# A change to a kernel

A Trainium2 kernel in Tile. Each change is traced through the code before it is run; then its result is given, and at the end why.

## The inputs

From the reference program:

~~~python
D_MODEL = 1024
BATCH = 1
SEQ = 512
DEPTH = 1
N_META = 16
BLOCK = 128
LEAD_PAD = BLOCK - N_META
SB_HEAD_DIM = 64
SB_WIDTH = D_MODEL // 2
SB_HEADS = SB_WIDTH // SB_HEAD_DIM
HG_HEAD_DIM = 128
HG_WIDTH = D_MODEL - SB_WIDTH
HG_HEADS = HG_WIDTH // HG_HEAD_DIM
MIX_WIDTH = SB_WIDTH + HG_WIDTH
IN_SPLITS = [SB_WIDTH, SB_WIDTH, SB_WIDTH, HG_WIDTH, HG_WIDTH, HG_WIDTH, HG_WIDTH]
IN_PROJ_WIDTH = sum(IN_SPLITS)
N_GROUPS = 4
EXPERTS_PER_GROUP = 8
N_EXPERTS = N_GROUPS * EXPERTS_PER_GROUP
TOP_K_IN_GROUP = 2
EXPERT_FF = D_MODEL // 2
MOE_BLOCK = 128
EPS = 1e-6
CHUNK = 64
CONV_CH = D_MODEL
CONV_K = 31
D_INNER = 2 * D_MODEL
HEAD_DIM = 64
N_HEADS = D_INNER // HEAD_DIM
N_GROUPS_2 = 8
HEADS_PER_GROUP = N_HEADS // N_GROUPS_2
D_STATE = 128
SSM_CONV_K = 4
XBC_CH = D_INNER + 2 * N_GROUPS_2 * D_STATE
FFN_HIDDEN = ((8 * D_MODEL // 3 + 255) // 256) * 256
RMS_EPS = 1e-6
LN_EPS = 1e-5
OFF_Z = 2 * CONV_CH
OFF_XBC = OFF_Z + D_INNER
OFF_DT = OFF_XBC + XBC_CH
def setup_inputs(seed=0):
    out = dict(first_inputs(seed))
    for name, value in second_inputs(seed + 1).items():
        if name != "x":
            out[name + "_2"] = value
    return out
def setup_inputs(seed=0):
    import zlib
    import numpy as np
    out = dict(_drawn_inputs(seed))
    spreads = {}
    factors = {'b_router_group': 2.891,
     'b_router_expert': 4.405,
     'gate_b_2': 8.0,
     'glu_b_2': 5.987,
     'conv_dw_b_2': 3.212,
     'conv_ln_b_2': 6.348,
     'conv_pw_b_2': 3.91,
     'ssm_conv_b_2': 2.851}
    for name, (base, spread) in spreads.items():
        noise = np.random.default_rng([zlib.crc32(name.encode()), seed]).standard_normal(out[name].shape)
        drawn = base * np.exp(spread * noise) if base else spread * noise
        out[name] = jnp.asarray(drawn.astype(out[name].dtype))
    for name, factor in factors.items():
        out[name] = (out[name] * factor).astype(out[name].dtype)
    return out
~~~

## The kernel

This version passes the check below. Parts that the changes do not touch are left out, as marked.

~~~python
from contextlib import ExitStack, contextmanager, nullcontext
import concourse.bass as bass
import concourse.tile as tile
from concourse import mybir
from concourse._compat import with_exitstack
F32 = mybir.dt.float32
F32R = mybir.dt.float32r
BF16 = mybir.dt.bfloat16
I32 = mybir.dt.int32
U8 = mybir.dt.uint8
AF = mybir.ActivationFunctionType
OP = mybir.AluOpType
AX = mybir.AxisListType
PSUM = bass.MemoryType.PSUM
DRAM = bass.MemoryType.DRAM
P = 128
D = 1024
T = 512
NT = 4
KD = 8
NMETA = 16
NE = 32
FF = 512
CAP = 64
RA = 4
NB = 8
NC = 4
def dap(t, off, ap):
    return bass.AP(tensor=t.tensor, offset=t.offset + off, ap=ap)
class Ctx:
    pass
class Tags:
    def __init__(self, **pools):
        self.pools, self.n = pools, {}
    def tile(self, shape, dtype, name, tag, bufs=None):
        ps = self.pools[tag]
        i = self.n[tag] = self.n.get(tag, -1) + 1
        p = ps[i % len(ps)]
        return p.tile(shape, dtype, name=name, tag=tag, bufs=bufs or ps.count(p))
def make_consts(g):
    nc, cp = g.nc, g.const
    rel = cp.tile([P, P], F32, name="rel")
    nc.gpsimd.iota(rel, pattern=[[1, P]], base=0, channel_multiplier=-1,
                   allow_small_or_imprecise_dtypes=True)
    g.rel = rel
    def cmp(name, op, val=0.0, scale=None, dt=F32):
        t = cp.tile([P, P], dt, name=name)
        if scale is None:
            nc.vector.tensor_scalar(t, rel, val, None, op0=op)
        else:
            nc.vector.tensor_scalar(t, rel, val, scale, op0=op, op1=OP.mult)
        return t
    g.cmp = cmp
    g.ident = cmp("ident", OP.is_equal)
    g.eps = cp.tile([P, 1], F32, name="epsc")
    nc.vector.memset(g.eps, 1e-6)
    g.epsl = cp.tile([P, 1], F32, name="epslc")
    nc.vector.memset(g.epsl, 1e-5)
def more_consts(g):
# ... lines 60 to 62 left out
    g.ones = cp.tile([P, P], F32, name="ones")
    V.memset(g.ones, 1.0)
def rows128(a, nrow, off=0):
    return dap(a, off, [[P, nrow], [1, P]])
def ring_tile(g):
# ... lines 68 to 70 left out
    if g.ringb is not None:
# ... lines 72 to 79 left out
def split(g, w, shape, pool=None):
# ... lines 81 to 84 left out
    hv = hi.rearrange("p (k n) -> p k n", k=shape[0])
    lv = lo.rearrange("p (k n) -> p k n", k=shape[0])
# ... lines 87 to 90 left out
    nc.tensor.matmul(ps, ah, bh, start=first, stop=False)
    nc.tensor.matmul(ps, ah, bl, start=False, stop=False)
    nc.tensor.matmul(ps, al, bh, start=False, stop=last)
def gemm_feat(g, ws, xh, xl, evac):
    for c in range(2 * len(ws)):
        wh, wl = split(g, ws[c // 2][:, :, (c % 2) * P:(c % 2 + 1) * P], (KD, P))
        ps = g.psum.tile([P, 512], F32, name="psg", tag="t4", bufs=5)
        for k in range(KD):
            mm3(g.nc, ps, wh[:, k], wl[:, k], xh[:, k], xl[:, k], k == 0, k == KD - 1)
        evac(c, ps)
def to_feat(g, x, gain, xh, xl, xf=None):
    nc = g.nc
    for k in range(KD):
        ps = g.psum.tile([P, 512], F32, name="pst", tag="g")
        for c in range(NT):
            nc.tensor.transpose(ps[:, c * P:(c + 1) * P], x[:, c, k * P:(k + 1) * P], g.ident)
        gk = gain[:, k:k + 1] if gain is not None else 1.0
        if xh is not None:
            nc.scalar.activation(xh[:, k], ps, AF.Copy, scale=gk)
            nc.vector.scalar_tensor_tensor(xl[:, k], ps, gk, xh[:, k], op0=OP.mult, op1=OP.subtract)
        if xf is not None:
            nc.vector.tensor_copy(xf[:, k], ps)
def norm_chunk(g, pool, src, c, rows=P):
    nc = g.nc
    junk = pool.tile([P, D], F32, name="junk", tag="junk", bufs=1)
    ss = pool.tile([P, 1], F32, name="ss", tag="ss", bufs=4)
    nc.scalar.activation(junk[:rows], src, AF.Square, accum_out=ss[:rows])
    rt = pool.tile([P, 1], F32, name="rt", tag="rt", bufs=4)
    nc.scalar.activation(rt[:rows], ss[:rows], AF.Sqrt, bias=g.eps[:rows], scale=1.0 / D)
    rs = pool.tile([P, 1], F32, name="rs", tag="rs", bufs=4)
    nc.vector.reciprocal(rs[:rows], rt[:rows])
    return rs
@contextmanager
def in_order(g):
    te, tc = g.nc.tensor, g.tc
    saved = te.matmul, te.transpose
    def wrap(f):
        return lambda *a, **k: tc.keep_in_program_order(f(*a, **k))
    try:
        te.matmul, te.transpose = wrap(saved[0]), wrap(saved[1])
        yield
    finally:
        del te.matmul, te.transpose
def gemm_krow(g, src, nk, rowlen, xget, out_feat, evac, banks, tail=0, first=0, more=None, steps=False, kx=3):
    nc = g.nc
    kc = 2
    acc = []
    for tag in banks:
        if tag[0] == "2":
            t = g.psum.tile([P, 2, 512], F32, name="acc" + tag, tag=tag[1:], bufs=g.psum_z if tag == "2z" else 3)
            acc += [t[:, 0], t[:, 1]]
        else:
            acc.append(g.psum.tile([P, 512], F32, name="acc" + tag, tag=tag))
    def xsplit(k, pool, bufs):
        x = xget(k)
        xh = pool.tile([P, T], F32R, name="kxh", tag="kxh", bufs=bufs)
        xl = pool.tile([P, T], F32R, name="kxl", tag="kxl", bufs=bufs)
        nc.scalar.activation(xh, x, AF.Copy)
        nc.vector.tensor_tensor(xl, x, xh, op=OP.subtract)
        return xh, xl
    def mm(i, k, xs, ws):
        (xh, xl), (wh, wl) = xs, ws
        if out_feat:
            cs = slice(i * P, (i + 1) * P)
            mm3(nc, acc[i], wh[:, cs], wl[:, cs], xh, xl, k == 0, k == nk - 1)
        else:
            c, n = i // 2, i % 2
            cs, ns = slice(c * P, (c + 1) * P), slice(n * 512, n * 512 + 512)
            mm3(nc, acc[i], xh[:, cs], xl[:, cs], wh[:, ns], wl[:, ns], k == 0, k == nk - 1)
    held = []
    order = list(range(first, nk, kc)) + list(range(0, first, kc))
    n = 0
    for k0 in order:
        kt = min(kc, nk - k0)
        w = load_w(g, src, k0 * P, kt, rowlen, 0, 1024)
        for kk in range(kt):
            k = k0 + kk
            pool = more[0] if more is not None and nk - tail <= n < nk - tail + more[1] else None
            wh, wl = split(g, w[:, kk:kk + 1, :], (1, 1024), pool)
            ws = (wh[:, 0], wl[:, 0])
            xs = xsplit(k, pool or g.kx, more[1] if pool else kx)
# ... lines 172 to 177 left out
    if steps:
        with in_order(g):
            todo = []
            for i in range(8):
                for k, xs, ws in held:
                    mm(i, k, xs, ws)
                todo = [e for e in todo if next(e, False) is None]
                e = evac(i, acc[i])
                if next(e, False) is None:
                    todo.append(e)
            while todo:
                todo = [e for e in todo[::-1] if next(e, False) is None][::-1]
        return
    for i in range(8):
        for k, xs, ws in held:
            mm(i, k, xs, ws)
        if held:
            evac(i, acc[i])
    for i in range(8 if not held else 0):
        evac(i, acc[i])
def gemm_tok4(g, ws, xh, xl, evac):
    ps = [g.psum.tile([P, 512], F32, name="pst4", tag="t4", bufs=5) for _ in range(NT)]
    for i in range(KD // 2):
        wh, wl = split(g, ws[i // 2][:, 2 * (i % 2):2 * (i % 2) + 2, :], (2, 512))
        for c in range(NT):
            cs = slice(c * P, (c + 1) * P)
            for kk in range(2):
                k = 2 * i + kk
                mm3(g.nc, ps[c], xh[:, k, cs], xl[:, k, cs], wh[:, kk], wl[:, kk], k == 0, k == KD - 1)
    for c in range(NT):
        evac(c, ps[c])
def phase1(g, I, dbg):
    nc, tc = g.nc, g.tc
    V = nc.vector
    x_ap = I["x"]
    w_in = I["w_in"]
    WROW = 3584
    hpool = g.hst.enter_context(tc.tile_pool(name="hres", bufs=1, side="right"))
    x = hpool.tile([P, NT, D], F32, name="x")
    k_st = ExitStack()
    mixp = g.hst.enter_context(tc.tile_pool(name="mixp", bufs=1, side="right"))
    g.mixp = mixp
    mix = mixp.tile([P, 8, T], F32, name="mix", tag="mix")
    kp = k_st.enter_context(tc.tile_pool(name="p1k", bufs=1, side="right"))
    sbo = k_st.enter_context(tc.tile_pool(name="sbo", bufs=1, side="right"))
    xt_st = ExitStack()
    pa = xt_st.enter_context(tc.tile_pool(name="p1", bufs=1, side="right"))
    ps_st = ExitStack()
    psg = ps_st.enter_context(tc.tile_pool(name="ps1g", bufs=2, space=PSUM, side="right"))
    pst_st = ExitStack()
    g.psum = Tags(g=[psg, psg], ho=[psg], t4=[pst_st.enter_context(tc.tile_pool(name="ps1", bufs=1, space=PSUM))])
    hg_st = ExitStack()
    hgo = hg_st.enter_context(tc.tile_pool(name="hgo", bufs=1))
    xh = pa.tile([P, KD, T], F32R, name="xh")
    xl = pa.tile([P, KD, T], F32R, name="xl")
    xmT = pa.tile([P, KD, 32], F32, name="xmT")
    g.split = xt_st.enter_context(tc.tile_pool(name="split", bufs=2, side="right"))
    pt = xt_st.enter_context(tc.tile_pool(name="ptmp", bufs=1, side="right"))
    lb_st = ExitStack()
    lbp = lb_st.enter_context(tc.tile_pool(name="lbp", bufs=1, side="right"))
    lb = lbp.tile([P, 512], F32, name="lb")
    lb1 = lbp.tile([P, 512], F32, name="lb1")
    pn_st = ExitStack()
    pn = pn_st.enter_context(tc.tile_pool(name="p1n", bufs=1, side="right"))
    raw = pn.tile([P, P], F32, name="vec1_raw")
    V.memset(raw, 0.0)
    o_gmix, o_sb, o_hg, g.o_gffn = 0, 8, 12, 16
    raw0 = pn.tile([KD, P], F32, name="raw0")
    nc.scalar.dma_start(raw0, rows128(I["g_mix"], KD))
    wf = []
    for c in range(NT):
        nc.sync.dma_start(x[:, c], dap(x_ap, c * P * D, [[D, P], [1, D]]))
        if c % 2:
            wf.append(load_w(g, w_in, c // 2 * 4 * P, 4, WROW, 2048, 512))
    for o, (name, n) in ((0, ("g_mix", 8)), (8, ("sb_gain", 4)), (12, ("hg_gain", 4)), (16, ("g_ffn", 8))):
        nc.sync.dma_start(raw[o:o + n, :], rows128(I[name], n))
    rt0 = pn.tile([P, 1], F32, name="rt0")
    nc.scalar.activation(rt0, g.eps, AF.Sqrt)
    gm = pn.tile([P, D], F32, name="gm")
    for n in range(2):
        ps = g.psum.tile([P, 4, P], F32, name="pgn", tag="g")
        for k in range(4):
            r = o_gmix + 4 * n + k
            nc.tensor.matmul(ps[:, k], g.ident[:KD, r:r + 1].to_broadcast([KD, P]), raw0, start=True, stop=True)
        V.tensor_copy(gm[:, 512 * n:512 * n + 512], ps.rearrange("p k j -> p (k j)"))
    for c in range(NT):
        rs = norm_chunk(g, pn, x[:, c], c)
        xn = pn.tile([P, D], F32, name="xn", bufs=2)
        V.scalar_tensor_tensor(xn, x[:, c], rs, gm, op0=OP.mult, op1=OP.mult)
        for i in range(2):
            ps = g.psum.tile([P, 4, P], F32, name="pst", tag="t4", bufs=5)
# ... lines 269 to 275 left out
    def w_cols(c0):
        return [load_w(g, w_in, 0, KD, WROW, c0 + 256 * r, 256) for r in range(2)]
    vec = g.const.tile([P, P], F32, name="vec1")
    g.vec1 = vec
    ps = g.psum.tile([P, 512], F32, name="psv", tag="g")
    nc.tensor.transpose(ps[:, :P], raw, g.ident)
    V.tensor_copy(vec, ps[:, :P])
    xm = pn.tile([NMETA, D], F32, name="xm")
    nc.sync.dma_start(xm, I["meta_tokens"])
    lg = pn.tile([P, 2, 512], F32, name="lg")
    nc.sync.dma_start(lg, dap(I["lb_logits"], 0, [[0, P], [512, 2], [1, 512]]))
# ... lines 287 to 289 left out
    ps = g.psum.tile([P, 512], F32, name="pst", tag="g")
    for k in range(KD):
        nc.tensor.transpose(ps[:, k * NMETA:(k + 1) * NMETA], xm[:, k * P:(k + 1) * P], g.ident[:NMETA, :NMETA])
    V.tensor_copy(xmT[:, :, :NMETA], ps[:, :KD * NMETA].rearrange("p (k m) -> p k m", k=KD))
# ... lines 294 to 304 left out
    def ctile(name, dt=F32, shape=(P, P)):
        return kp.tile(list(shape), dt, name=name)
# ... lines 307 to 350 left out
    V.tensor_copy(mu, m)
    masks[0] = mu
    zb = kp.tile([1, P], BF16, name="zb")
    V.memset(zb, 0.0)
    pn_st.close()
    def meta_tok(ws):
        ps = g.psum.tile([P, 512], F32, name="psm", tag="t4", bufs=5)
        for r in range(2):
            for i in range(4):
                nc.tensor.matmul(ps[32 * i:32 * i + 32, :], xmT[:, 4 * r + i, :], ws[r][:, i],
                                 start=(r == 0), stop=(r == 1), tile_position=(0, 32 * i))
        s = pt.tile([P, 512], F32, name="mpart", tag="pt")
        V.tensor_copy(s, ps)
        ps = g.psum.tile([P, 512], F32, name="psm", tag="t4", bufs=5)
        nc.tensor.matmul(ps, r4, s, start=True, stop=True)
        return ps
    logf = hgo.tile([P, NT, 512], F32, name="logf")
    kin = hgo.tile([P, NT, 512], F32, name="kin")
    ih = hgo.tile([P, NT, 512], F32, name="ih")
    lfm, kim, ihm = (hgo.tile([NMETA, 512], F32, name=n) for n in ("lfm", "kim", "ihm"))
    vm = sbo.tile([P, 512], F32, name="vm")
    qT = sbo.tile([P, 4, T], F32, name="qT")
    kmT = sbo.tile([P, 4, 32], F32, name="kmT")
    xf = x.rearrange("p c d -> p (c d)")
    vt = xf[:, :2048].rearrange("p (c n) -> p c n", c=NT)
    kT = xf[:, 2048:].rearrange("p (c n) -> p c n", c=4)
    def f_evac(c, ps, rows=P):
        lf = logf[:, c] if rows == P else lfm
        kk = kin[:, c] if rows == P else kim
        nc.scalar.activation(lf, ps[:rows], AF.Sigmoid)
        nc.scalar.activation(kk, ps[:rows], AF.Sigmoid, scale=-1.0)
        V.tensor_mul(lf, lf, lb1[:rows])
        V.tensor_add(lf, lf, lb[:rows])
        V.tensor_mul(kk, kk, lb1[:rows])
    def silu_to(i):
        def evac(c, ps):
            s = pt.tile([P, 512], F32, name="sig", tag="pt")
            nc.scalar.activation(s, ps, AF.Sigmoid)
            V.tensor_mul(mix[:, i + c], ps, s)
        return evac
    gemm_tok4(g, wf, xh, xl, f_evac)
# ... lines 392 to 395 left out
    hw_ = xt_st.enter_context(tc.tile_pool(name="hgw", bufs=1, side="right"))
    def ht(tag, shape=(P, 512), bufs=1, dt=F32):
        return hw_.tile(list(shape), dt, name=tag, tag=tag, bufs=bufs)
    def head_norm(ps, sq, ones, scale, gain, idx):
        nc.scalar.activation(sq, ps, AF.Square)
        pm = g.psum.tile([P, 512], F32, name="psn", tag="g")
        nc.tensor.matmul(pm, ones, sq, start=True, stop=True)
        nc.scalar.activation(sq, pm, AF.Ln, bias=g.eps, scale=scale)
        nc.scalar.activation(sq, sq, AF.Exp, scale=-0.5)
        V.scalar_tensor_tensor(mix[:, idx], ps, gain, sq, op0=OP.mult, op1=OP.mult)
    def hg_heads(hh):
        H = []
        for h in hh:
            q = Ctx()
            q.hs, q.hq = slice(h * P, (h + 1) * P), mix[:, 4 + h]
            ps = g.psum.tile([P, 512], F32, name="psb", tag="g")
# ... lines 412 to 415 left out
            ps = g.psum.tile([P, 512], F32, name="psk", tag="g")
# ... lines 417 to 428 left out
        def level(q, b, lh, rh):
            pl = g.psum.tile([P, NT, P], F32, name="psl", tag="g")
# ... lines 431 to 457 left out
            nc.scalar.activation(U, dif, AF.Exp, scale=-1.0)
            nc.scalar.activation(dif, dif, AF.Exp)
            nc.gpsimd.tensor_tensor(U, U, q.kt, op=OP.mult)
            V.tensor_tensor(dif, dif, q.hq, op=OP.mult)
            level(q, 0, U, dif)
        for h, q in zip(hh, H):
            ps = g.psum.tile([P, 3, P], F32, name="pss", tag="g")
            for c in range(3):
                nc.tensor.matmul(ps[:, c], trisl, logf[:, c, q.hs], start=True, stop=True)
            kd = ht("kd", (P, 3, P))
            nc.scalar.activation(kd, ps, AF.Exp)
            nc.gpsimd.tensor_tensor(kd, kd, kin[:, :3, q.hs], op=OP.mult)
            pv = g.psum.tile([P, NT, P], F32, name="pkv", tag="g")
            nc.tensor.matmul(pv[:, 3, :], kim[:, q.hs], ihm[:, q.hs], start=True, stop=True)
            for c in range(3):
                nc.tensor.matmul(pv[:, c, :], kd[:, c], ih[:, c, q.hs], start=True, stop=True)
            S = ht("S", (P, NT, P))
            V.tensor_copy(S[:, 0], pv[:, 3])
            for c in range(3):
                V.scalar_tensor_tensor(S[:, c + 1], S[:, c], q.eb[:, c:c + 1], pv[:, c], op0=OP.mult, op1=OP.add)
            o = g.psum.tile([P, 512], F32, name="oh", tag="ho")
            for c in range(NT):
                cs = slice(c * P, (c + 1) * P)
                nc.tensor.matmul(o[:, cs], ih[:, c, q.hs], q.sc[:, c], start=True, stop=False)
                nc.tensor.matmul(o[:, cs], S[:, c], q.qb[:, cs], start=False, stop=True)
            head_norm(o, ht("sq"), g.ones, 1.0 / P, vec[:, o_hg + h:o_hg + h + 1], 4 + h)
            nc.gpsimd.tensor_tensor(mix[:, 4 + h], mix[:, 4 + h], mix[:, h], op=OP.mult)
    def v_proj():
        w = w_rows(1024)
        gemm_tok4(g, w, xh, xl, lambda c, ps: V.tensor_copy(vt[:, c], ps))
        V.tensor_copy(vm, meta_tok(w))
    def k_proj():
        w = w_cols(512)
        gemm_feat(g, w, xh, xl, lambda c, ps: V.tensor_copy(kT[:, c], ps))
        ps = g.psum.tile([P, 4, 32], F32, name="psm", tag="t4", bufs=5)
        for c in range(4):
            for k in range(KD):
                nc.tensor.matmul(ps[:, c], w[c // 2][:, k, (c % 2) * P:(c % 2 + 1) * P], xmT[:, k],
                                 start=(k == 0), stop=(k == KD - 1))
        V.tensor_copy(kmT, ps)
    def q_proj():
        gemm_feat(g, w_cols(0), xh, xl, lambda c, ps: nc.scalar.activation(qT[:, c], ps, AF.Copy, scale=0.125))
    def softplus(z, out, tmp):
        nc.scalar.activation(tmp, z, AF.Abs)
        nc.scalar.activation(tmp, tmp, AF.Exp, scale=-1.0)
        nc.scalar.activation(tmp, tmp, AF.Ln, bias=1.0)
        V.scalar_tensor_tensor(out, z, 0.0, tmp, op0=OP.max, op1=OP.add)
    def sb_pair(hp):
        run = runs = None
        def parts(name, x, n):
            if n < 256:
                return (x,)
            pool = sp_ if name == "s" else sq_
            hi = pool.tile([P, 2, 512], F32R, name=name + "h", bufs=2)
            lo = pool.tile([P, 2, 512], F32R, name=name + "l", bufs=2)
            V.tensor_copy(hi[:, :, :n], x[:, :, :n])
            (V if name == "s" else nc.gpsimd).tensor_tensor(lo[:, :, :n], x[:, :, :n], hi[:, :, :n], op=OP.subtract)
            return hi, lo
        def minus(zz, name, xs, a, n, last):
            ms = {("tri", 1): ntri, ("tri", 2): ntr, ("ones", 1): nones, ("ones", 2): nor}
            for i, x in enumerate(xs):
                nc.tensor.matmul(zz, ms[name, len(xs)], x[:, a, :n], start=False,
                                 stop=(last and i == len(xs) - 1), skip_group_check=True)
# ... lines 521 to 530 stand in the diff
            tmp = sp_.tile([P, 2, 512], F32, name="sbt", tag="sbt", bufs=2)
            spt = sp_.tile([P, 2, 512], F32, name="spt", tag="spt", bufs=4)
            softplus(z[:, :, :N], spt[:, :, :N], tmp[:, :, :N])
            dg = spt[:, :, :P]
            nc.gpsimd.affine_select(out=dg, in_=dg, pattern=[[0, 2], [1, P]], compare_op=OP.is_gt,
# ... lines 536 to 544 stand in the diff
            nc.gpsimd.affine_select(out=dg, in_=dg, pattern=[[0, 2], [1, P]], compare_op=OP.is_gt,
                                    fill=0.0, base=0, channel_multiplier=-1)
            if run is not None:
                nc.gpsimd.tensor_tensor(spt[:, :, P:N], spt[:, :, P:N], run[:, :, :N - P], op=OP.add)
            run, runs = spt, (sums if run is None else parts("r", spt, N))
            for a in range(2):
                h = 2 * hp + a
                nc.tensor.matmul(o[64 * a:64 * a + 64, P * j:], vt[:, j, 64 * h:64 * h + 64], wt[:, a, :N],
                                 start=False, stop=False, skip_group_check=True, tile_position=(0, 64 * a))
        zm = g.psum.tile([P, 512], F32, name="zm", tag="g")
        for a in range(2):
            nc.tensor.matmul(zm[32 * a:32 * a + 32, :], kmT[64 * a:64 * a + 64, hp, :],
                             qT[64 * a:64 * a + 64, hp, :], start=True, stop=False, skip_group_check=True,
                             tile_position=(64 * a, 32 * a))
        tmp, spm, wm = (sq_.tile([P, 512], F32, name=n) for n in ("mt", "spm", "wm"))
        softplus(zm[:64], spm[:64], tmp[:64])
        nc.tensor.matmul(zm[:64], ntri32[:64, :64], spm[:64], start=False, stop=False, skip_group_check=True)
        for a in range(2):
            for i, r in enumerate(runs):
# ... lines 564 to 566 left out
        for a in range(2):
            h = 2 * hp + a
            nc.tensor.matmul(o[64 * a:64 * a + 64, :], vm[32 * a:32 * a + 32, 64 * h:64 * h + 64],
                             wm[32 * a:32 * a + 32, :], start=False, stop=True, skip_group_check=True,
                             tile_position=(32 * a, 64 * a))
        head_norm(o, sq_.tile([P, 512], F32, name="sq", bufs=2) if hp < 3 else kT[:, 3], b64, 1.0 / 64,
                  vec[:, o_sb + hp:o_sb + hp + 1], hp)
    pre = nc.scalar.preload_act_table_set("natural_log_exp_and_others")
    tc.keep_in_program_order(pre)
    with tc.issue_after(pre.ins):
# ... lines 577 to 581 left out
        ps = g.psum.tile([P, 512], F32, name="pss", tag="g")
# ... lines 583 to 585 left out
        hg_heads((0, 1))
        k_proj()
        hg_heads((2, 3))
        q_proj()
        v_proj()
        xt_st.close()
        pst_st.close()
        a_st, b_st = ExitStack(), ExitStack()
        sp_ = b_st.enter_context(tc.tile_pool(name="sb", bufs=1, side="right"))
        ntr, nor = (sp_.tile([P, P], F32R, name=n) for n in ("ntr", "nor"))
        V.tensor_copy(ntr, ntri)
        V.tensor_copy(nor, nones)
        nom = sp_.tile([P, 96], F32R, name="nom")
        V.tensor_scalar(nom, nones[:, :96], 0.0, None, op0=OP.mult)
        V.tensor_copy(nom[:, 32:64], nones[:, :32])
        sq_ = b_st.enter_context(tc.tile_pool(name="sb2", bufs=1, side="right"))
        psz = a_st.enter_context(tc.tile_pool(name="ps1z", bufs=1, space=PSUM))
# ... lines 603 to 609 stand in the diff
        for hp in range(4):
            sb_pair(hp)
            if hp == 0:
                p3_params(g, g.psum)
        b_st.close()
        k_st.close()
    if dbg is not None and "o_sbT" in dbg:
        for i in range(4):
            nc.sync.dma_start(dbg["o_sbT"][i * P:(i + 1) * P, :], mix[:, i])
            nc.sync.dma_start(dbg["o_hgT"][i * P:(i + 1) * P, :], mix[:, 4 + i])
    h = x
    g.rb = ExitStack()
    ringb = g.rb.enter_context(tc.tile_pool(name="ringb", bufs=NB))
    g.rp = g.rb.enter_context(tc.tile_pool(name="route", bufs=1))
    rt = route_tiles(g)
    mn_st = g.mn_st = ExitStack()
    mnp = mn_st.enter_context(tc.tile_pool(name="mnp", bufs=1))
    mnl = g.mnl = mnp.tile([P, NT, D], F32R, name="mnl")
    g.mnh = None
    w_st = ExitStack()
    g.split = w_st.enter_context(tc.tile_pool(name="split1", bufs=4, side="right"))
    g.kx = w_st.enter_context(tc.tile_pool(name="kx0", bufs=1, side="right"))
    got = {}
    def loads():
        for c in range(NT):
            nc.scalar.dma_start(x[:, c], dap(x_ap, c * P * D, [[D, P], [1, D]]))
        g.wr = g.kx.tile([P, KD, 36], F32, name="wr")
        nc.scalar.dma_start(g.wr[:, :, 0:4], dap(I["w_router_group"], 0, [[4, P], [4 * P, KD], [1, 4]]))
        nc.scalar.dma_start(g.wr[:, :, 4:36], dap(I["w_router_expert"], 0, [[32, P], [32 * P, KD], [1, 32]]))
        V.tensor_tensor(g.wr, g.wr, g.gcol[:, :, None].to_broadcast([P, KD, 36]), op=OP.mult)
    def evac(i, ps):
        got["ps", i] = ps
        if i == 0:
            loads()
        if i >= 6:
            yield from chunk(i // 2, (i % 2,), (ps,))
        elif i % 2:
            yield from chunk(i // 2, (0, 1), (got["ps", i - 1], ps))
    def chunk(c, ns, banks):
        if 0 in ns:
            got["ss"] = g.kx.tile([P, 4], F32, name="ss", tag="ss", bufs=4)
            got["pl"] = banks[0]
        ss, bank = got["ss"], got["pl"]
        pl = bank[:, :36]
        hT = {}
        for n, ps in zip(ns, banks):
            hv = h[:, c, 512 * n:512 * n + 512]
            V.tensor_add(hv, hv, ps)
        yield
        for n, ps in zip(ns, banks):
            for k in range(4):
                kk = 4 * n + k
                nc.tensor.transpose(ps[:, k * P:(k + 1) * P], h[:, c, kk * P:(kk + 1) * P], g.ident)
        for n, ps in zip(ns, banks):
            hT[n] = g.kx.tile([P, 4, P], F32, name="hT", bufs=3)
            V.tensor_copy(hT[n], ps.rearrange("p (k t) -> p k t", k=4))
            junk = g.kx.tile([P, 512], BF16, name="junk")
            nc.scalar.activation(junk, h[:, c, 512 * n:512 * n + 512], AF.Square, accum_out=ss[:, n:n + 1])
        if 1 in ns:
            rs = g.rsn[:, c:c + 1]
            V.tensor_add(ss[:, 2:3], ss[:, 0:1], ss[:, 1:2])
            nc.scalar.activation(ss[:, 3:4], ss[:, 2:3], AF.Ln, bias=g.eps, scale=1.0 / D)
            nc.scalar.activation(rs, ss[:, 3:4], AF.Exp, scale=-0.5)
        yield
        for n in ns:
            for k in range(4):
                nc.tensor.matmul(pl, hT[n][:, k], g.wr[:, 4 * n + k], start=(n + k == 0), stop=(n == 1 and k == 3))
        if 1 not in ns:
            return
        if 1 in ns:
            V.scalar_tensor_tensor(g.L[:, c], pl, rs, g.br, op0=OP.mult, op1=OP.add)
            if g.mnh is None:
                g.mnh = mixp.tile([P, NT, D], F32R, name="mnh", tag="mix")
            mnh = g.mnh
            nc.scalar.activation(mnh[:, c], h[:, c], AF.Copy, scale=rs)
            for n in range(2):
                v = slice(512 * n, 512 * n + 512)
                t = g.kx.tile([P, 512], F32, name="mnt")
                nc.scalar.activation(t, h[:, c, v], AF.Copy, scale=rs)
                nc.gpsimd.tensor_tensor(mnl[:, c, v], t, mnh[:, c, v], op=OP.subtract)
        choose(g, rt, c)
        if c == 0:
            yield
            yield
            yield
            places(g, rt, 0, bank)
        got[c] = bank
        if c < NT - 1:
            return
        got["pz"] = [g.psum.tile([P, 2, 2, 2 * P], F32, name="pz", tag="z") for _ in range(2)]
        for d in range(NT):
            if d < NT - 1:
                places(g, rt, d + 1, got[d + 1])
            first_rows(d)
    def first_rows(c):
        for k in range(KD):
            ks = slice(k * P, (k + 1) * P)
            px = got["pz"][k // 4][:, k // 2 % 2, k % 2]
            nc.tensor.matmul(px, g.mnh[:, c, ks], rt.oh[c], start=(c == 0 and k % 2 == 0), stop=False,
# ... lines 709 to 715 stand in the diff
    w_st.close()
    g.a_st, g.rt = a_st, rt
    g.wi, g.ringb = 0, ringb
    if dbg is not None and "h1" in dbg:
        for c in range(NT):
            nc.sync.dma_start(dbg["h1"][c * P:(c + 1) * P, :], h[:, c])
    return h
def route_consts(g, I):
    nc, V = g.nc, g.nc.vector
    mc = g.const
    def iota_row(name, n, base=0, step=1):
        t = mc.tile([P, n], F32, name=name)
        nc.gpsimd.iota(t, pattern=[[step, n]], base=base, channel_multiplier=0, allow_small_or_imprecise_dtypes=True)
        return t
    g.ios = iota_row("ios", 2 * P)
    g.io32 = iota_row("io32", 32)
    g.io4 = g.io32[:, 0:4]
# ... lines 733 to 743 left out
    nc.scalar.dma_start(g.br[:, 0:4], dap(I["b_router_group"], 0, [[0, P], [1, 4]]))
    nc.scalar.dma_start(g.br[:, 4:36], dap(I["b_router_expert"], 0, [[0, P], [1, 32]]))
    g.gcol = g.vec1[:, g.o_gffn:g.o_gffn + KD]
def route_tiles(g):
    rp, rt = g.rp, Ctx()
    def small(name, *shape):
        return rp.tile([P] + list(shape), F32, name=name)
# ... lines 751 to 757 left out
    rt.oh = [None] * NT
    return rt
def slots(g, rt, d, cs):
    V = g.nc.vector
    for c in cs:
        at = rt.srel[:, :, c, d] if d else rt.far[:, :, c]
        rt.oh[c] = g.rp.tile([P, 2 * P], F32R, name=f"oh{c}", tag=f"oh{c}")
        t = g.rp.tile([P, 2 * P], F32, name="ot_", tag=f"ot{c % 2}")
        V.tensor_scalar(t, g.ios, at[:, 0:1], None, op0=OP.is_equal)
        V.scalar_tensor_tensor(rt.oh[c], g.ios, at[:, 1:2], t, op0=OP.is_equal, op1=OP.add)
def choose(g, rt, c):
# ... lines 769 to 771 left out
    vk = g.kx.tile([P, 2, NE], F32, name="vk", tag="vk", bufs=4)
    k4 = g.kx.tile([P, 4], F32, name="k4", tag="k4", bufs=4)
# ... lines 774 to 788 left out
def places(g, rt, c, bank):
# ... lines 790 to 794 left out
    posj = g.kx.tile([P, 2, NE], F32, name="posj", tag="vk", bufs=4)
    V.tensor_tensor(posj, rt.O[:, :, c], pr[:, None, :].to_broadcast([P, 2, NE]), op=OP.mult)
    V.tensor_reduce(rt.pos[:, :, c], posj, axis=AX.X, op=OP.add)
    ok = g.kx.tile([P, 2], F32, name="ok", tag="k4", bufs=4)
# ... lines 799 to 814 left out
def moe(g, I, h, dbg):
# ... lines 816 to 818 left out
    g.ringc = st.enter_context(tc.tile_pool(name="ringc", bufs=NC, side="right"))
    def pieces():
        for p in range(NE // 2):
            for src in ("w_expert_gate", "w_expert_up"):
                for r in range(2):
                    for e in (2 * p, 2 * p + 1):
                        yield (I[src], r * 4 * P, 4, FF, 0, FF, e * D * FF)
            for n in range(2):
                for e in (2 * p, 2 * p + 1):
                    yield (I["w_expert_down"], 0, 4, D, 512 * n, 512, e * D * FF)
# ... lines 829 to 843 left out
    wk = wk_st.enter_context(tc.tile_pool(name="moew", bufs=1, side="right"))
# ... lines 845 to 847 left out
    for k in range(KD):
        px = g.pz[k // 4][:, k // 2 % 2, k % 2]
# ... lines 850 to 872 left out
    pp = ps2.enter_context(tc.tile_pool(name="ps2", bufs=1, space=PSUM))
    cnt = nc.values_load(rt.cmaxi[0:1, 0:1], min_val=0, max_val=T)
    with tc.If(cnt > CAP):
# ... lines 876 to 888 left out
        with tc.For_i(0, NE, 1) as e:
# ... lines 890 to 892 left out
            wsrc = [I[n][0, bass.ds(e, 1)].rearrange("o (k p) n -> p (o k) n", p=P)
                    for n in ("w_expert_gate", "w_expert_up", "w_expert_down")]
            for f in range(4):
                fs = slice(f * P, (f + 1) * P)
                w1 = wk.tile([P, KD, P], F32, name="ow1", tag="yh")
                w2 = wk.tile([P, KD, P], F32, name="ow2", tag="yl")
                w3 = wk.tile([P, D], F32, name="ow3", tag="og_")
# ... lines 900 to 927 left out
        ps = pp.tile([P, 512], F32, name="pc", tag="c", bufs=2)
# ... lines 929 to 933 left out
        ps = pp.tile([P, 512], F32, name="pl", tag=tag[0], bufs=tag[1])
        nc.tensor.matmul(ps, g.ident, h[:, c, 512 * n:512 * n + 512], start=True, stop=False)
        return ps
    def sums(c, n, ps, ohT, yh, yl):
# ... lines 938 to 941 left out
        nc.gpsimd.tensor_tensor(hp[:, c, ns], tt[:, c, ns], gpr[:, ns], op=OP.mult)
# ... lines 943 to 952 left out
    def gain_rows(name, i, tag):
        o = p3.offs[name][i]
        t = wk.tile([P, D], F32, name="gr", tag=tag)
# ... lines 956 to 974 left out
    def gather():
        xg = [wk.tile([P, 4, 2 * P], F32, name="xg", tag=f"xg{i}") for i in range(2)]
        for kk in range(4):
            px = pp.tile([P, 2, 2 * P], F32, name="px", tag="g", bufs=2)
            for k in range(2):
                ks = slice((2 * kk + k) * P, (2 * kk + k + 1) * P)
                for c in range(NT):
                    nc.tensor.matmul(px[:, k, :], mnh[:, c, ks], rt.oh[c], start=(c == 0), stop=False)
                    nc.tensor.matmul(px[:, k, :], mnl[:, c, ks], rt.oh[c], start=False, stop=(c == NT - 1))
# ... lines 984 to 987 left out
    p3.x2d = g.dram.tile([T, D], F32, name="x2d")
    p3.r1 = g.const.tile([P, NT], F32, name="r1")
    units = []
    for p in range(NE // 2):
# ... lines 992 to 994 left out
        if p % 2 == 0:
            og2 = onehots(p // 2)
            xg = gather() if p else xg0
            if p == NE // 2 - 2:
                mn_st.close()
                hp = tt_st.enter_context(tc.tile_pool(name="hpp", bufs=1, side="right")).tile(
                    [P, NT, D], F32, name="hp")
                tt = g.mixp.tile([P, NT, D], F32, name="tt", tag="mix")
# ... lines 1003 to 1014 left out
        for j in range(2):
            ps = pp.tile([P, FF], F32, name=f"pgu{j}", tag=f"gu{j}")
            for k in range(KD):
                for i in range(2):
                    nc.tensor.matmul(ps[64 * i:64 * i + 64], xg[k // 4][:, k % 4, q0 + 64 * i:q0 + 64 * i + 64],
                                     ws[4 * j + 2 * (k // 4) + i][:, k % 4],
                                     start=(k == 0), stop=(k == KD - 1), tile_position=(0, 64 * i))
# ... lines 1022 to 1036 left out
        yh = wk.tile([P, D], F32R, name="yh")
        yl = wk.tile([P, D], F32R, name="yl")
        for n in range(2):
# ... lines 1040 to 1045 left out
            ps = pp.tile([P, 512], F32, name="py", tag="y", bufs=2)
# ... lines 1047 to 1054 left out
            if last and n == 0:
                for c in range(NT):
                    mm = sums(c, n, rows[c], ohT, yh, yl)
# ... lines 1058 to 1062 left out
    p3.cp = p3.st.enter_context(tc.tile_pool(name="p3c", bufs=1))
# ... lines 1064 to 1066 left out
    xh = p3.xh = xpool.tile([P, KD, T], F32R, name="xh3")
    xl = p3.xl = xpool.tile([P, KD, T], F32R, name="xl3")
    r1s = []
    for c in range(NT):
        sums(c, 1, rows[c], ohT, yh, yl)
        sm = wk.tile([P, 4], F32, name="fsm", bufs=4)
        V.tensor_add(sm[:, 0:2], fs[:, c, 0], fs[:, c, 1])
        V.tensor_scalar(sm[:, 2:3], sm[:, 0:1], 1e-6 / D, 1e-12, op0=OP.mult, op1=OP.add)
        V.scalar_tensor_tensor(sm[:, 2:3], sm[:, 1:2], 1.0 / D, sm[:, 2:3], op0=OP.mult, op1=OP.add)
# ... lines 1076 to 1080 left out
        for i in range(2):
            ps = pp.tile([P, 4, P], F32, name="pst", tag=("g", "y")[i], bufs=2)
            for k in range(4):
                nc.tensor.matmul(ps[:, k], hp[:, c, (4 * i + k) * P:(4 * i + k + 1) * P], dg, start=True, stop=True)
# ... lines 1085 to 1088 left out
    for c in range(NT):
        sm, rr = r1s[c]
        nc.scalar.activation(rr[:, 1:2], sm[:, 0:1], AF.Sqrt, bias=g.eps, scale=1.0 / D)
# ... lines 1092 to 1101 left out
def p3_loads(g, I, pool):
# ... lines 1103 to 1105 left out
    for name, items in (
# ... lines 1107 to 1112 left out
        n = sum(r for _, r in items)
# ... lines 1114 to 1116 left out
        for a, r in items:
            nc.sync.dma_start(raw[r0:r0 + r, :], rows128(I[a], r, off=124 * P if name == "tdw1" else 0))
# ... lines 1119 to 1122 left out
    for a in range(2):
        nc.sync.dma_start(q.dsk[64 * a:64 * a + 64, :], dap(I["d_skip_2"], a, [[0, 64], [2, 16]]))
    q.dtb = g.const.tile([NH, 2], F32, name="dtb")
    nc.sync.dma_start(q.dtb[:, 0:1], dap(I["dt_bias_2"], 0, [[1, NH], [1, 1]]))
    nc.sync.dma_start(q.dtb[:, 1:2], dap(I["a_log_2"], 0, [[1, NH], [1, 1]]))
# ... lines 1128 to 1130 left out
        ps = pp.tile([P, 512], F32, name="psv", tag="g")
# ... lines 1132 to 1143 left out
def phase3(g, I, h, out, dbg):
# ... lines 1145 to 1148 left out
    w2 = I["w_in_2"]
# ... lines 1150 to 1154 left out
    g.psum = pp = ps_st.enter_context(tc.tile_pool(name="ps3", bufs=2, space=PSUM))
# ... lines 1156 to 1158 left out
    o_gb, o_fpre, _ = q.offs["tg"]
# ... lines 1160 to 1164 left out
    def load_cols(src, rowlen, cols):
        w = ring_tile(g)
        n = sum(c for _, c in cols)
        v = w[:, :KD * n].rearrange("p (k n) -> p k n", k=KD)
        o = 0
        for c0, cn in cols:
            nc.sync.dma_start(v[:, :, o:o + cn], dap(src, c0, [[rowlen, P], [P * rowlen, KD], [1, cn]]))
            o += cn
        return v
    def proj(w, c, tag="g", m=P):
        hi = g.split.tile([P, 1024], F32R, name="hi", tag="hi")
        lo = g.split.tile([P, 1024], F32R, name="lo", tag="lo")
        wh = hi[:, :KD * m].rearrange("p (k n) -> p k n", k=KD)
        wl = lo[:, :KD * m].rearrange("p (k n) -> p k n", k=KD)
# ... lines 1179 to 1181 left out
        ps = pp.tile([P, 512], F32, name="psg", tag=tag)
        for k in range(KD):
            mm3(nc, ps[:m], wh[:, k], wl[:, k], xh[:, k], xl[:, k], k == 0, k == KD - 1)
# ... lines 1185 to 1189 left out
    lnp = ln_st.enter_context(tc.tile_pool(name="lnp", bufs=1, side="right"))
    gw_st = ExitStack()
    wk = gw_st.enter_context(tc.tile_pool(name="gw", bufs=2, side="right"))
# ... lines 1193 to 1243 left out
    def conv(ct, vp):
        acc = cv[:, ct]
        V.tensor_scalar(acc, vp[:, 0:T], dww(0, ct), tb[:, o_dwb + ct:o_dwb + ct + 1], op0=OP.mult, op1=OP.add)
        for k in range(1, 31):
            V.scalar_tensor_tensor(acc, vp[:, k:k + T], dww(k, ct), acc, op0=OP.mult, op1=OP.add)
    def group(gi):
# ... lines 1250 to 1260 left out
        for j in range(4):
# ... lines 1262 to 1266 left out
            acc = wk.tile([P, T], F32, name="xacc", tag="t0")
            V.tensor_scalar(acc, xp[:, 0:T], tsc[:, ct:ct + 1], tb[:, o_scb + ct:o_scb + ct + 1],
                            op0=OP.mult, op1=OP.add)
            for k in range(1, 4):
                V.scalar_tensor_tensor(acc, xp[:, k:k + T], tsc[:, 32 * k + ct:32 * k + ct + 1], acc,
                                       op0=OP.mult, op1=OP.add)
            th = wk.tile([P, T], F32, name="xth", tag="t1")
            nc.scalar.activation(th, acc, AF.Tanh, scale=0.5)
            uo = wk.tile([P, T], F32, name=f"u{j}")
            V.scalar_tensor_tensor(uo, th, 1.0, acc, op0=OP.add, op1=OP.mult)
# ... lines 1277 to 1287 left out
        px = [pp.tile([P, 2, 256], F32, name="px3", tag="tr")[:, i] for _ in range(2) for i in range(2)]
# ... lines 1289 to 1307 left out
        S = wk.tile([P, 3, 256], F32, name="S3", bufs=1)
# ... lines 1309 to 1356 left out
        nc.tensor.matmul(pm, g.ones, sq[:, 0], start=True, stop=True)
# ... lines 1358 to 1374 left out
    nc.tensor.matmul(pm, g.ones, s1, start=True, stop=True)
    s2 = lnp.tile([P, T], F32, name="lns2", tag="s")
    for k in range(8):
        V.scalar_tensor_tensor(cv[:, k], pm, -1.0 / D, cv[:, k], op0=OP.mult, op1=OP.add)
# ... lines 1379 to 1383 left out
    nc.tensor.matmul(pm, g.ones, s2, start=True, stop=True)
    rs = lnp.tile([P, T], F32, name="lnr", tag="s")
    nc.scalar.activation(rs, pm, AF.Ln, bias=g.epsl, scale=1.0 / D)
# ... lines 1387 to 1405 left out
    hp2 = h_st.enter_context(tc.tile_pool(name="hres2", bufs=1, side="right"))
    h = hp2.tile([P, NT, D], F32, name="h3")
    m_st = ExitStack()
    kp_ = m_st.enter_context(tc.tile_pool(name="kx", bufs=2, side="right"))
    g.kx = kp_
    mix = kp_.tile([P, 8, T], F32, name="mix", bufs=1)
    kt_st = ExitStack()
    ktp = kt_st.enter_context(tc.tile_pool(name="kt", bufs=2, side="right"))
# ... lines 1414 to 1422 left out
    def so_evac(i, ps):
        if dbg is not None and "ssm" in dbg:
# ... lines 1425 to 1427 left out
        V.scalar_tensor_tensor(mix[:, i], gts[8 + i], 1.0, ps, op0=OP.add, op1=OP.mult)
    def pw_evac(i, ps):
        t = ktp.tile([P, T], F32, name="pwt", tag="pwt")
        nc.scalar.activation(t, ps, AF.Identity, scale=0.5, bias=tb[:, o_pwb + i:o_pwb + i + 1])
        if dbg is not None and "conv" in dbg:
            nc.sync.dma_start(dbg["conv"][i * P:(i + 1) * P, :], t)
        V.scalar_tensor_tensor(t, gts[i], 1.0, t, op0=OP.add, op1=OP.mult)
        V.tensor_add(mix[:, i], mix[:, i], t)
# ... lines 1436 to 1447 left out
    gemm_krow(g, I["ssm_out_w_2"], 16, D, so_get, True, so_evac, B3, tail=2)
    gemm_krow(g, I["conv_pw_w_2"], 8, D, lambda k: cv[:, k], True, pw_evac, B3, tail=2)
# ... lines 1450 to 1452 left out
    more = mk_st.enter_context(tc.tile_pool(name="mk", bufs=2, side="right"))
    np_st = ExitStack()
    np_ = np_st.enter_context(tc.tile_pool(name="nrm4", bufs=1))
    gp = bcast_row(np_, "gpost", I["mix_post_g_2"], D)
    gf = bcast_row(np_, "gfpre", I["ffn_pre_g_2"], D)
    def rms(pool, ss, scale):
        rt = pool.tile([P, 2], F32, name="rt2", tag="rt2", bufs=4)
        V.tensor_add(rt[:, 0:1], ss[:, 0:1], ss[:, 1:2])
        nc.scalar.activation(rt[:, 1:2], rt[:, 0:1], AF.Sqrt, bias=g.eps, scale=1.0 / D)
# ... lines 1462 to 1466 left out
    def add_normed(pool, gain, i, ps, scale, done):
        c, n = i // 2, i % 2
        ns = slice(512 * n, 512 * n + 512)
        if n == 0:
            got["ss"] = pool.tile([P, 2], F32, name="ss2", tag="ss2", bufs=4)
            got["t"] = pool.tile([P, D], F32, name="nt", tag="nt", bufs=3)
        ss, t = got["ss"], got["t"]
        junk = pool.tile([P, 512], F32, name="junk", tag="junk", bufs=1)
        nc.scalar.activation(junk, ps, AF.Square, scale=scale, accum_out=ss[:, n:n + 1])
        V.tensor_tensor(t[:, ns], ps, gain[:, ns], op=OP.mult)
        got[n] = ps
# ... lines 1478 to 1483 left out
    got = {}
    def mo_done(c, n):
        ns = slice(512 * n, 512 * n + 512)
        if n == 0:
            got["s4"] = np_.tile([P, 2], F32, name="ss4", tag="ss4", bufs=4)
            got["hg"] = np_.tile([P, D], F32, name="hg", tag="nt", bufs=3)
        s4, hg = got["s4"], got["hg"]
        junk = np_.tile([P, 512], F32, name="junk", tag="junk", bufs=1)
        nc.scalar.activation(junk, h[:, c, ns], AF.Square, accum_out=s4[:, n:n + 1])
# ... lines 1493 to 1498 left out
        for i in range(2):
            ps = got[i].rearrange("p (k t) -> p k t", k=4)
# ... lines 1501 to 1505 left out
        if dbg is not None and "xmid" in dbg:
            nc.sync.dma_start(dbg["xmid"][c * P:(c + 1) * P, :], h[:, c])
    gemm_krow(g, I["w_out_2"], 8, D, lambda k: mix[:, k], False,
# ... lines 1509 to 1513 left out
    fp = f_st.enter_context(tc.tile_pool(name="ffn", bufs=1, side="right"))
    act = fp.tile([P, HID // P, T], F32, name="act")
    for f in range(HID // P):
        w = load_cols(I["w_gate_up_2"], 2 * HID, [(128 * f, 128), (HID + 128 * f, 128)])
# ... lines 1518 to 1521 left out
    fo = f_st.enter_context(tc.tile_pool(name="fo", bufs=1, side="right"))
    g.kx = f_st.enter_context(tc.tile_pool(name="kx2", bufs=2, side="right"))
    gp2 = bcast_row(fo, "gpost2", I["ffn_post_g_2"], D)
    def fo_done(c, n):
        ns = slice(512 * n, 512 * n + 512)
        nc.sync.dma_start(dap(out, c * P * D + 512 * n, [[D, P], [1, 512]]), h[:, c, ns])
    gemm_krow(g, I["w_down_2"], HID // P, D, lambda k: act[:, k], False,
# ... lines 1529 to 1536 left out
def tile_kernel(ctx: ExitStack, tc: tile.TileContext, I, out, dbg=None, upto=9):
# ... lines 1538 to 1543 left out
    g.dram = ctx.enter_context(tc.tile_pool(name="dram", bufs=1, space=DRAM))
# ... lines 1545 to 1549 left out
    h = phase1(g, I, dbg)
    moe(g, I, h, dbg)
    if upto >= 3:
        phase3(g, I, h, out, dbg)
# ... lines 1554 to 1556 left out
_INS = ['x', 'meta_tokens', 'lb_logits', 'g_mix', 'w_in', 'sb_gain', 'hg_gain', 'w_out', 'g_ffn',
# ... lines 1558 to 1564 left out
def kernel(**inputs):
# ... lines 1566 to 1572 left out
    for name in _INS:
        a = _np.ascontiguousarray(inputs[name])
        arrays[f"in_{name}_dram"] = a
        args[name] = nc.dram_tensor(f"in_{name}_dram", a.shape, _mybir.dt.from_np(a.dtype),
                                    kind="ExternalInput").ap()
    outs = []
    for i, (shape, dtype) in enumerate(_OUTS):
        dt = _mybir.dt.from_np(_np.dtype(dtype))
        outs.append(nc.dram_tensor(f"out_{i}_dram", shape, dt, kind="ExternalOutput").ap())
# ... lines 1582 to 1585 left out
~~~

## The check

Each version is built for the chip and then run in the instruction-level simulator with its race detector on. The run must end, and the outputs must be finite and agree with the reference within bounds. A version can fail by a data race, a semaphore race, a deadlock, NaN or inf, wrong values, a read of memory that it has not written, or a refusal by the build. The simulator fills memory that was never written with NaN and refuses most reads of bytes that still belong to an earlier tile. Tile gives a tile its slot at its first write; tiles of one tag take their slots in the order in which the code first writes them, while other ready work may be reordered; a deadlock over slots is found when the kernel is built.

## Change 1, to the kernel above

~~~diff
--- before.py
+++ after.py
@@ -521,10 +521,11 @@
         o = g.psum.tile([P, 512], F32, name="o", tag="o")
         for j in (3, 2, 1, 0):
             N = T - P * j
-            z = g.psum.tile([P, 2, 512], F32, name="z", tag="z")
+            one = 2 * N <= 512
+            z = g.psum.tile([P, 2, 256 if one else 512], F32, name="z", tag="s" if one else "z")
             for a in range(2):
                 nc.tensor.matmul(z[:, a, :N], kT[64 * a:64 * a + 64, hp, P * j:P * j + P],
-                                 qT[64 * a:64 * a + 64, hp, P * j:], start=True, stop=False,
+                                 qT[64 * a:64 * a + 64, hp, P * j:], start=not (one and a), stop=False,
                                  skip_group_check=True)
             if j == 3:
                 nc.tensor.matmul(o, zb, zb[:, 0:1].to_broadcast([1, 512]), start=True, stop=False, skip_group_check=True)
@@ -536,9 +537,9 @@
                                     fill=0.0, base=0, channel_multiplier=-1)
             sums = parts("s", spt, N)
             for a in range(2):
-                minus(z[:, a, :N], "tri", sums, a, N, run is None)
+                minus(z[:, a, :N], "tri", sums, a, N, run is None and (a == 1 or not one))
                 if run is not None:
-                    minus(z[:, a, P:N], "ones", runs, a, N - P, True)
+                    minus(z[:, a, P:N], "ones", runs, a, N - P, a == 1 or not one)
             wt = sq_.tile([P, 2, 512], F32, name="wt", tag="wt", bufs=2)
             nc.scalar.activation(wt[:, :, :N], z[:, :, :N], AF.Exp)
             dg = wt[:, :, :P]
@@ -603,7 +604,7 @@
         ps_st.close()
         hg_st.close()
         pso = a_st.enter_context(tc.tile_pool(name="ps1o", bufs=1, space=PSUM, side="right"))
-        g.psum = Tags(z=[psz, psz], g=[psz, pso], o=[pso, pso])
+        g.psum = Tags(z=[psz, psz], s=[psz], g=[pso], o=[pso, pso])
         g.psum_z = None
         route_consts(g, I)
         p3_loads(g, I, kp)
@@ -709,7 +710,7 @@
                              skip_group_check=True)
             nc.tensor.matmul(px, mnl[:, c, ks], rt.oh[c], start=False, stop=(c == NT - 1 and k % 2 == 1),
                              skip_group_check=True)
-    gemm_krow(g, I["w_out"], KD, D, lambda k: mix[:, k], False, evac, ("2z", "2z", "g", "g", "o", "o"),
+    gemm_krow(g, I["w_out"], KD, D, lambda k: mix[:, k], False, evac, ("2z", "2z", "s", "g", "o", "o"),
               tail=3, first=4, steps=True, kx=4)
     fullest(g, rt, got["pl"])
     g.pz = got["pz"]
~~~

### Trace

1. The diff, hunk by hunk.
 - Hunk 1, `sb_pair`: `one = 2 * N <= 512`. The tile `z` becomes [P,2,256] under tag "s" when `one` holds, else [P,2,512] under "z". `start` becomes `not (one and a)`.
 - Hunk 2: the `last` argument of the two `minus` calls is held back to a == 1 when `one` holds.
 - Hunk 3: the tag map becomes z=[psz, psz], s=[psz], g=[pso], o=[pso, pso]. Tag "g" falls from two slots to one.
 - Hunk 4: `gemm_krow` for `w_out` takes ("2z","2z","s","g","o","o") in place of two "g" banks.

2. PSUM space. A [P,2,512] F32 tile takes 4096 bytes per partition, or two banks. `psz` holds z with bufs = ps.count(p) = 2, four banks, plus s with one, five in all. `pso` holds g with one and o with two, three in all. The sum is eight. Before the change, z took four banks, g one in each pool, and o two, also eight. The [P,2,256] tile is 2 * 256 * 4 = 2048 bytes, exactly one bank, the same as the [P,512] accumulator that later takes tag "s". The space closes.

3. Trips of `for j in (3, 2, 1, 0)`.
 - j=3: N=128, 256 <= 512, one bank; columns 0..127 and 256..383.
 - j=2: N=256, 512 <= 512, one bank; columns 0..255 and 256..511.
 - j=1: N=384, 768 > 512, two banks.
 - j=0: N=512, two banks.
 No index leaves the tile: `z[:, a, P:N]` at j=2 is 128..255.

4. Can one "g" slot deadlock? In `sb_pair`, `zm` takes g, is read into `wm`, and then `head_norm` takes g for `pm`. The last use of `zm` produces `wm`, which the o matmul reads before `head_norm` starts, so `zm` is free by then. `p3_params` makes a `psv` tile under "g"; its surrounding lines are left out, and the printed ones show no second live g tile. Nothing printed forms a cycle.

5. Can one "s" slot deadlock? j=3 reads z by `softplus`, adds into it, and reads it by the Exp into `wt`. The j=2 tile waits for that Exp, which does not wait for j=2. The next pair's j=3 waits for j=2's Exp in the same way. This closes, at the cost of overlap.

6. Do the accumulators of `w_out` get distinct banks? "2z" twice gives four accumulators, then s, g, o, o give eight. `tag[0] == "2"` is false for "s", so it takes the single-tile branch, and `Tags` knows "s". `pz` later takes two z tiles, after accumulators 0..3 have been consumed. The count agrees with the eight of `for i in range(8)`.

7. The has_written bits at j=3. The matmul of a=0 has start=True: M is 128, so all four quadrants of the bank are cleared, and columns 0..127 are written with bits set. The matmul of a=1 has start=False on 256..383, whose bits are clear, so it overwrites. Then `minus` adds to both with start=False. The Trainium skill, on PSUM, allows exactly this: the first matmul alone starts, and the groups use disjoint columns. Could the scheduler issue a=1 first? Both write one bank of one tile, and Tile keeps such a TensorE pair in queue order, so the earlier one leads. The flags close on issue order.

8. The stop flags. At j=3 `run is None`: a=0 gets last False, a=1 gets True. At j=2 the "tri" calls get False and the "ones" calls get a == 1. The stop bit has no effect on data, and `skip_group_check=True` is present. This closes.

9. Which part of the array does each z matmul use? The operands are `kT[64 * a:64 * a + 64, ...]` and `qT[64 * a:64 * a + 64, ...]`, K = 64. a=0 starts at partition 0 and a=1 at partition 64, so they run in row tiles 0 and 64. The output covers partitions 0..127 both times. Before the change, z[:, 0] and z[:, 1] were 2048 bytes apart, in two banks. Now at j=3 and j=2 both lie in one bank and in all four quadrants.

10. Does anything order the two writes? They stand next to each other on TensorE with no wait, and write disjoint columns. The Trainium skill on the TensorEngine says matmuls in different row groups run concurrently, starting about 4 ns apart, and in order of start and end. The skill's PSUM page says different row tiles may not access one bank at the same time, that software must keep them apart, and that such writes of one tiling mode into one bank × quadrant raise a collision. Tile leaves TensorE pairs to queue order, which does not cover this case. With 128 or 256 columns each, the streams overlap.

11. Do other matmuls in the kernel share a bank across row tiles? `zm` uses tile_position (64a, 32a), outputs at partitions 0 and 32; the final o matmuls use (32a, 64a), outputs at 0 and 64. Those are different quadrants. The `minus` matmuls contract all 128 partitions. The o matmuls with `vt` use column tiles. So the new z pair is the only printed one of one tiling mode that meets in the same quadrants.

12. Weighing. Space, slots, start flags and stop flags hold. The riskiest access is the a=1 matmul into the bank that a=0 is still writing from another row tile, and no line orders it. It occurs at j=3 of the first pair on every schedule that issues them back to back. The forecast is a PSUM bank conflict reported as a race; the remaining doubt is whether the check models row tiles of one engine.

Verdict before the run: it fails with a data race (chance of passing: 30 in 100).

### Result

The version failed with a data race.

~~~text
PsumBankConflict: PSUM bank conflict (core 0): PE WRITE(z_1893) and the earlier PE WRITE(z_1893) both use PSUM bank 0, partitions 0-31, and nothing orders them: the earlier instruction is PE instruction #964 and engine PE is only synchronized with PE instructions through #963. PSUM collision: two Tensor Engine matmuls from different row tiles (stationary operands at SBUF partitions 0 and 64, tiling mode 64x128) write the same PSUM bank quadrant (partitions 0-127 and 0-127) without ordering. The PE array runs different row tiles of one tiling mode concurrently; on trn2 this is NRT error 1004 (PSUM_COLLISION) at 4 or more fp32 columns per matmul and silently wrong sums at 1-2 columns.
Prior Instruction I-1894 :  PE Matmult wait:S[DVE_49]>=199 out=[dt.float32@z_1893_set:[[512, 128], [1, 128]]] in=[dt.float32@qT_347_set+384:[[2048, 64], [1, 128]], dt.float32@x_74_set+2432:[[4096, 64], [1, 128]]] start_tensor_calc=True stop_tensor_calc=False tile_size=(64, 128) tile_position=(0, 0) 
Current Instruction I-1895 :  PE Matmult out=[dt.float32@z_1893_set+256:[[512, 128], [1, 128]]] in=[dt.float32@qT_347_set+131456:[[2048, 64], [1, 128]], dt.float32@x_74_set+264576:[[4096, 64], [1, 128]]] start_tensor_calc=False stop_tensor_calc=False tile_size=(64, 128) tile_position=(64, 0)  update:S[PE_49]+=2
~~~

## Trying a fix

Steps 9 and 10 found this fault. I-1894 (#964) writes `z_1893` from row tile 0, I-1895 writes it at +256 from row tile 64; both are PE writes to bank 0, and PE is synchronized only through #963. A repair must make a=1 wait for a=0, here through another engine.

~~~diff
--- before.py
+++ after.py
@@ -528,4 +528,6 @@
                                  qT[64 * a:64 * a + 64, hp, P * j:], start=not (one and a), stop=False,
                                  skip_group_check=True)
+                if one and a == 0:
+                    V.tensor_copy(z[:, 1, 0:1], z[:, 0, 0:1])
             if j == 3:
                 nc.tensor.matmul(o, zb, zb[:, 0:1].to_broadcast([1, 512]), start=True, stop=False, skip_group_check=True)
~~~

The copy reads a column that a=0 wrote and writes one that a=1 overwrites, so both orders become semaphore waits at j=3 and j=2. VectorE leaves the cleared bits alone, so a=1 still overwrites instead of adding. No slot or byte of space is added. What remains is a simulator objection to the vector write inside the open group, or a fault of the single "g" and "s" slots hidden so far; both look unlikely. Chance of passing: 85 in 100.

The patched version passed the check.

The run confirms that the waits satisfy the race detector and that the values stay within bounds with the vector write inside the open group; on a chip the patched version was not run. The patch cures the fault and keeps the one-bank tile, but gives up the overlap of the two row tiles at `j=3` and `j=2`. "must make a=1 wait" is too strong: separate banks would also do. No other printed pair of matmuls needs such a wait.

## Why change 1 failed

The deciding rule is on the Trainium skill's PSUM page: two TensorE writes from different row tiles of one tiling mode must not meet unordered in one bank × quadrant, even in disjoint columns. Before the change the same two matmuls were protected by the 4096-byte tile, which put `z[:, 0]` and `z[:, 1]` in separate banks.

A chip would be harmed too: the skill's page measured error 1004 at four or more fp32 columns, and here there are 128, or 256 at `j=2`.

The trace in hindsight. Steps 9 and 10 decided it, and both hold. The offsets 384 and 2432 (2048 + 384) confirm step 12's place, `j=3` of the first pair. The first result settles that step's doubt: the checker does model row tiles of one engine.

Step 4 rested partly on left-out lines, those of `p3_params` and the rest of the `zm` block. A deadlock over slots is found when the kernel is built, so the build bears out the slots of steps 4 to 6.

The failing run stopped before it could test the values that steps 7 and 8 predict. The patched version keeps those start and stop flags and passed, which bears them out in the simulator. Step 7 leaned on issue order for the start flag; in the patched version the copy adds semaphore waits to that order.

To carry over. When a change packs two matmul outputs into one PSUM bank, check the start partitions of their stationary operands and their tiling mode: if the row tiles differ in one tiling mode and the outputs share a quadrant, disjoint columns and queue order do not make it safe.
